# A change to a kernel

A Trainium2 kernel in raw Bass. Each change is traced through the code before it is run; then its result is given, and at the end why.

## The inputs

From the reference program:

~~~python
D_MODEL = 1024
BATCH = 1
SEQ = 512
DEPTH = 1
N_META = 16
D_SSD = D_MODEL
D_CONF = D_MODEL
D_MIX = D_SSD + D_CONF
SSD_HEADDIM = 64
SSD_HEADS = D_SSD // SSD_HEADDIM
SSD_GROUPS = 4
SSD_HPG = SSD_HEADS // SSD_GROUPS
SSD_STATE = 128
SSD_CONV = 4
SSD_CHUNK = 128
D_XBC = D_SSD + 2 * SSD_GROUPS * SSD_STATE
CONF_KERNEL = 31
D_IN = D_SSD + D_XBC + SSD_HEADS + 2 * D_CONF
PEER_HEADS = 8
PEER_NKEYS = 128
PEER_EXPERTS = PEER_NKEYS * PEER_NKEYS
PEER_DKEY = 256
PEER_TOPK = 16
PEER_BLOCK = 256
EPS = 1e-5
HEAD_DIM = 64
N_Q_HEADS = 8
N_KV_HEADS = 2
Q_REP = N_Q_HEADS // N_KV_HEADS
ATTN_WIDTH = N_Q_HEADS * HEAD_DIM
KV_WIDTH = N_KV_HEADS * HEAD_DIM
WINDOW = 128
ATTN_BLOCK = 128
N_GMLP_GROUPS = 8
GMLP_WIDTH = D_MODEL - ATTN_WIDTH
GMLP_GROUP_DIM = GMLP_WIDTH // N_GMLP_GROUPS
CHUNK = 128
MIX_WIDTH = ATTN_WIDTH + GMLP_WIDTH
IN_WIDTH = ATTN_WIDTH + 2 * KV_WIDTH + 2 * GMLP_WIDTH
N_EXPERTS = 32
TOP_K = 4
D_FF = D_MODEL
SWIGLU_LIMIT = 7.0
SWIGLU_ALPHA = 1.702
def setup_inputs(seed=0):
    out = dict(first_inputs(seed))
    for name, value in second_inputs(seed + 1).items():
        if name != "x":
            out[name + "_2"] = value
    return out
def setup_inputs(seed=0):
    import zlib
    import numpy as np
    out = dict(_drawn_inputs(seed))
    spreads = {}
    factors = {'ssd_conv_b': 2.778,
     'ssd_D': 10.657,
     'conf_conv_b': 3.146,
     'conf_ln_g': 2.779,
     'conf_ln_b': 5.152,
     'b_in_2': 3.62,
     'sinks_2': 49.815,
     'ln_v_g_2': 6.527,
     'ln_v_b_2': 24.121,
     'b_spatial_2': 4.153,
     'b_router_2': 4.347,
     'b_gate_2': 8.0,
     'b_up_2': 8.0,
     'b_down_2': 6.364,
     'ln2_b_2': 2.852,
     'ssd_norm_w': 2.751,
     'norm_ffn_w': 2.884,
     'b_out_2': 2.699}
    for name, (base, spread) in spreads.items():
        noise = np.random.default_rng([zlib.crc32(name.encode()), seed]).standard_normal(out[name].shape)
        drawn = base * np.exp(spread * noise) if base else spread * noise
        out[name] = __import__('jax').numpy.asarray(drawn.astype(out[name].dtype))
    for name, factor in factors.items():
        out[name] = (out[name] * factor).astype(out[name].dtype)
    return out
~~~

## The kernel

This version passes the check below. Parts that the changes do not touch are left out, as marked.

~~~python
from contextlib import ExitStack
import concourse.bass as bass
from concourse import mybir
F32 = mybir.dt.float32
F32R = mybir.dt.float32r
I32 = mybir.dt.int32
U32 = mybir.dt.uint32
BF16 = mybir.dt.bfloat16
ACT = mybir.ActivationFunctionType
ALU = mybir.AluOpType
AX = mybir.AxisListType
P = 128
D = 1024
KD = D // P
T = 512
M = T // P
META = 16
TA = T + META
# ... lines 19 to 30 left out
NK = 128
ds = bass.ds
def chained(eng, sem, start=0):
# ... lines 34 to 39 left out
class Stage:
    def __init__(self, nc, name):
        self.nc, self.name, self.ctx, self.sems = nc, name, ExitStack(), []
# ... lines 43 to 50 left out
    def sb(self, name, shape, dt=F32):
        return self.ctx.enter_context(self.nc.sbuf_tensor(f"{self.name}_{name}", shape, dt))
    def ps(self, name, shape, dt=F32):
        return self.ctx.enter_context(self.nc.psum_tensor(f"{self.name}_{name}", shape, dt))
    def sem(self, name):
        self.sems.append(self.nc.alloc_semaphore(f"{self.name}_{name}"))
        return self.sems[-1]
# ... lines 58 to 83 left out
def stage_norm_in(nc, c, a):
    with Stage(nc, "norm") as s:
# ... lines 86 to 95 left out
        squared, meaned, rooted, inverted, scaled = (s.sem(n) for n in ("squared", "meaned", "rooted", "inverted", "scaled"))
        turned, copied, high, low = (s.sem(n) for n in ("turned", "copied", "high", "low"))
# ... lines 98 to 101 left out
        with s.block() as block:
# ... lines 103 to 112 left out
            def _(act):
# ... lines 114 to 119 left out
                def scale(j, m):
# ... lines 121 to 177 left out
def stage_project(nc, c, a):
# ... lines 179 to 194 left out
    with Stage(nc, "proj") as s:
# ... lines 196 to 208 left out
        sg = spare[:, 0:2 * TA].rearrange("p (b t) -> p b t", b=2)
# ... lines 210 to 218 left out
        ps = s.ps("ps", [P, 8, 512])
# ... lines 220 to 224 left out
        sig, a_out, g_ready, conv_end, tapped, chain = (s.sem(n) for n in ("sig", "a_out", "g_ready", "conv_end", "tapped", "chain"))
# ... lines 226 to 240 left out
        with s.block() as block:
# ... lines 242 to 313 left out
            def _(act):
                def split(n):
                    act.wait_ge(w_in_sem[n % RING], 16 * (n // RING + 1))
                    act.activation(w_hi[:, n % RING, :, :], w[n % RING], ACT.Copy).then_inc(high, 1)
# ... lines 318 to 372 left out
            def _(dve):
# ... lines 374 to 404 left out
                def short_convs(x0):
                    last = {}
# ... lines 407 to 468 left out
def stage_ssd(nc, c, a):
    CH = M + 1
    with Stage(nc, "ssd") as s:
# ... lines 472 to 501 left out
        y_done, y_taken, st_done, s_ok = (s.sem(n) for n in ("y_done", "y_taken", "st_done", "s_ok"))
# ... lines 503 to 827 left out
        (res_in, used, done, y_high, w_high, y_low, w_low, evicted, squared, meaned, rooted, inverted) = (
            s.sem(n) for n in ("res_in", "used", "done", "y_high", "w_high", "y_low", "w_low", "evicted", "squared",
                               "meaned", "rooted", "inverted"))
# ... lines 831 to 907 left out
def stage_token_norm(nc, c, a, name, dst, dstT=None, centre=False, norm=True, row_w=None, row_b=None, col_w=None,
                     save=None, first=None):
    src = c.h
    with Stage(nc, name) as s:
        junk = s.sb("junk", [P, 2, D])
        rw = s.sb("rw", [P, D]) if row_w is not None else None
# ... lines 914 to 919 left out
        (w_in, summed, meaned, centred, squared, var, root, inv, scaled, turned, copied, saved, chain) = (
            s.sem(n) for n in ("w_in", "summed", "meaned", "centred", "squared", "var", "root", "inv", "scaled",
                               "turned", "copied", "saved", "chain"))
        n_w = 16 * sum(v is not None for v in (row_w, row_b, col_w))
        with s.block() as block:
# ... lines 925 to 956 left out
            def _(dve):
# ... lines 958 to 971 left out
                for m in range(M if norm else 0):
                    x = (dst if centre else src)[:, m, :]
                    if rw is None:
                        dve.tensor_scalar(dst[:, m, :], x, stat[:, 1, m:m + 1], None, ALU.mult).then_inc(scaled, 1)
                    else:
# ... lines 977 to 981 left out
                        ins.then_inc(scaled, 1)
                if dstT is None:
                    return
                for i in range(2 * M):
                    m, h = i // 2, i % 2
                    dve.wait_ge(turned, i + 1)
# ... lines 988 to 994 left out
                if first is not None:
                    dve.wait_ge(first_in, 16)
                    dve.wait_ge(scaled, 1)
                    step(dve.tensor_tensor(first[0], dst[:, 0, :], fw[:], ALU.mult))
            @block.tensor
            def _(pe):
                if dstT is None:
                    return
                for i in range(2 * M):
                    m, h = i // 2, i % 2
                    if h == 0 and norm:
                        pe.wait_ge(scaled, m + 1)
# ... lines 1007 to 1010 left out
                    t.then_inc(turned, 1)
NQ = 2 * PH
G = 4
TD = T - P
# ... lines 1015 to 1017 left out
STEPS = NK // 2
SCORED = 44
DIRECT = 4
def stage_retrieve(nc, c, a):
# ... lines 1022 to 1033 left out
    GROUPS_OF = SCORED // G
    with Stage(nc, "score") as s:
# ... lines 1036 to 1041 left out
        stash = s.sb("stash", [P, 2, G, TD])
# ... lines 1043 to 1058 left out
        H = s.ps("H", [P, H_BANKS, 512])
        s_ps = s.ps("s_ps", [P, 4, QT, NK])
# ... lines 1061 to 1066 stand in the diff
            s.sem(n) for n in ("keys_in", "s_done", "s_taken", "s_used", "chain", "centred",
                               "exped", "picks", "turned", "copied"))
# ... lines 1069 to 1076 left out
        def early_index(t):
            return order.index(("e", t))
        with s.block() as block:
            @block.sync
            def _(sp):
                def load(i):
                    kind, n = order[i]
                    sp.dma_start(w[:, i % R, :], wq_d[n] if kind == "q" else wd_d[DIRECT + n]).then_inc(w_in[i % R], 16)
                def save(g):
                    sp.wait_ge(taken, early_index(G * g + G - 1) + 1)
                    sp.dma_start(c.early[DIRECT + g * G:DIRECT + (g + 1) * G].rearrange("j p t -> p j t"), stash[:, g % 2, :, :]).then_inc(stashed[g % 2], 16)
# ... lines 1088 to 1090 left out
                saved = 0
                for i in range(R, TILES):
                    sp.wait_ge(w_l, i - R + 1)
                    load(i)
# ... lines 1095 to 1104 stand in the diff
                pool.wait_ge(w_l, 1)
                for i in range(1, TILES):
# ... lines 1107 to 1110 left out
            def _(pe):
# ... lines 1112 to 1120 left out
                def product(i):
# ... lines 1122 to 1125 left out
                    if i >= H_BANKS:
                        pe.wait_ge(taken, i - H_BANKS + 1)
# ... lines 1128 to 1133 left out
                def scores(u, i):
                    pe.wait_ge(taken, i - AFTER + 1)
# ... lines 1136 to 1146 left out
                for i in range(TILES):
# ... lines 1148 to 1150 left out
                    if i == turn_at:
                        pe.wait_ge(picks, UNITS)
                        pe.wait_ge(s_taken, 4 * UNITS)
                        for m in range(1, M):
                            for j in range(3):
                                t = pe.transpose(s_ps[:, m, j, :], pick[:, j, m, :], c.ident[:])
                            t.then_inc(turned, 1)
            @block.scalar
            def _(act):
                def split(i):
                    act.wait_ge(w_in[i % R], 16 * (i // R + 1))
                    act.activation(w_hi[:, i % R, :], w[:, i % R, :], ACT.Copy).then_inc(w_h, 1)
# ... lines 1163 to 1171 left out
                def evict(i):
                    kind, n = order[i]
                    act.wait_ge(done, i + 1)
                    if kind == "q":
                        if n >= QT:
                            act.wait_ge(s_done, 4 * (n // QT))
                        act.activation(q[:, n % QT, :], H[:, i % H_BANKS, :], ACT.Copy).then_inc(taken, 1)
                    else:
                        g = n // G
                        if g >= 2 and n % G == 0:
                            act.wait_ge(stashed[g % 2], 16 * (g // 2))
                        act.activation(stash[:, g % 2, n % G, :], H[:, i % H_BANKS, 0:TD], ACT.Gelu).then_inc(taken, 1)
# ... lines 1184 to 1205 left out
            def _(dve):
                step = chained(dve, chain)
                def scale(m):
# ... lines 1209 to 1251 left out
                for u in range(UNITS):
# ... lines 1253 to 1273 left out
                    row, col = (place[:, i, :, :].rearrange("p k h -> p h k") for i in range(2))
# ... lines 1275 to 1298 left out
def stage_gate_matrix(nc, c, a):
# ... lines 1300 to 1306 left out
    with Stage(nc, "gates") as s:
        hot = s.sb("hot", [P, R, 2, U, NK])
        out = s.sb("out", [P, 2, NK, TB])
        ps = s.ps("ps", [P, R, U, NK])
        minus = s.sb("minus", [P, TD])
        far = s.sb("far", [P, 2, NK])
        (weighed, g_done, taken, negated, spread, tented) = (s.sem(n) for n in (
            "weighed", "g_done", "taken", "negated", "spread", "tented"))
        saved = [s.sem(f"saved{b}") for b in range(2)]
# ... lines 1316 to 1324 left out
        stash = s.sb("stash", [P, 2, TD])
# ... lines 1326 to 1328 left out
        stashed = [s.sem(f"stashed{v}") for v in range(2)]
# ... lines 1330 to 1341 left out
        with s.block() as block:
# ... lines 1343 to 1374 left out
            def _(pe):
# ... lines 1376 to 1381 left out
                with pe.Fori(0, BATCHES) as b:
                    for g in range(per * R):
# ... lines 1384 to 1387 left out
                        pe.wait_ge(taken, n + 1)
# ... lines 1389 to 1409 left out
            def _(act):
                def early(t):
                    act.wait_ge(h_done, t + 1)
                    if 2 <= t < LOOPED:
                        act.wait_ge(stashed[t % 2], 16 * (t // 2))
                    if t == LOOPED:
                        act.wait_ge(saved[0], 16 * (BATCHES // 2))
                    act.activation(bent(t), H[:, t % 2, 0:TD], ACT.Gelu).then_inc(gelued, 1)
                def split(t):
                    if t < LOOPED + 2:
                        act.wait_ge(wd_in[t % 2], 16 * (t // 2 + 1))
                    else:
                        act.wait_ge(tail_in[t - LOOPED - 2], 16)
                    act.activation(wd_hi[:, t % 2, :], raw(t), ACT.Copy).then_inc(wd_h, 1)
                def distance(n):
                    if n >= 2:
                        act.wait_ge(tented, n - 1)
                    act.activation(far[:, n % 2, :], c.count[:], ACT.Abs, scale=-1.0,
                                   bias=c.idxT[:, 0, n * U + (U - 1):n * U + U]).then_inc(spread, 1)
                def tent(n):
                    at = n * U + (U - 1)
                    act.wait_ge(spread, n + 1)
                    act.activation(hot[:, n % R, 0, U - 1, :], far[:, n % 2, :], ACT.Relu, scale=minus[:, at:at + 1],
                                   bias=c.idxT[:, 2, at:at + 1]).then_inc(tented, 1)
                def take(b, g):
                    n = R * per * b + g
                    act.wait_ge(g_done, n + (R + 1))
                    act.activation(out[:, b % 2, :, g * U:g * U + U],
                                   ps[:, g % R, :, :].rearrange("p t i -> p i t"), ACT.Copy).then_inc(taken, 1)
# ... lines 1439 to 1442 left out
                act.sem_inc(taken, R)
                act.sem_inc(gelued, 2)
                act.wait_ge(negated, 1)
                distance(0)
# ... lines 1447 to 1453 stand in the diff
                    for g in range(per * R):
                        take(b, g)
                        if g == 0:
                            if b >= 1:
                                early(2 * b - 1)
                            split(2 * b + 1)
                        if g == 8:
                            early(2 * b)
                            split(2 * b + 2)
                early(LOOPED - 1)
                split(LOOPED + 1)
                for t in range(LOOPED, TILES):
                    early(t)
                    if t + 2 < TILES:
                        split(t + 2)
            @block.sync
            def _(sp):
# ... lines 1471 to 1476 left out
                def save(t):
                    sp.wait_ge(gelued, t + 3)
                    if t < LOOPED:
                        sp.dma_start(c.early[tile(t)], bent(t)).then_inc(stashed[t % 2], 16)
                    else:
                        sp.dma_start(c.early[tile(t)], bent(t)).then_inc(tail_saved, 16)
                load(0)
                load(1)
                for i in range(2):
                    sp.dma_start(c.wu[:, i, :, :], wu_d[2 * P * i:2 * P * i + 2 * P, D:2 * D].rearrange("(e p) n -> p e n", e=2)).then_inc(ahead, 16)
                    sp.dma_start(late[:, i, :], wd_d[STEPS + i]).then_inc(ahead, 16)
                for b in range(BATCHES):
# ... lines 1489 to 1493 left out
                    if b == BATCHES - 1:
                        sp.wait_ge(saved[0], 16 * (BATCHES // 2))
# ... lines 1496 to 1499 left out
                    sp.wait_ge(taken, R * per * (b + 1) + R)
                    sp.dma_start(c.gates[b], out[:, b % 2, :, :].rearrange("p i t -> p (i t)")).then_inc(saved[b % 2], 16)
                for t in range(LOOPED, KEPT):
                    save(t)
                for b in range(2):
                    sp.wait_ge(saved[b], 16 * (BATCHES // 2))
                    sp.wait_ge(stashed[b], 16 * BATCHES)
                sp.wait_ge(tail_saved, 16 * DIRECT)
                sp.wait_ge(ahead, 16 * 4)
def stage_peer_experts(nc, c, a):
# ... lines 1510 to 1513 left out
    with Stage(nc, "experts") as s:
        wd = c.hT[:].rearrange("p k t -> p (k t)").rearrange("p (j n) -> p j n", j=4)
        wu, hid = c.wu, c.hid
        wd_hi, wd_lo = (s.sb(f"wd_{n}", [P, 2, D], F32R) for n in ("hi", "lo"))
        wu_hi, wu_lo = (s.sb(f"wu_{n}", [P, 2, 2, D], F32R) for n in ("hi", "lo"))
        hid_hi, hid_lo = (s.sb(f"hid_{n}", [P, 2, TD], F32R) for n in ("hi", "lo"))
        new = s.sb("new", [P, 2, TD])
        new_hi, new_lo = (s.sb(f"new_{n}", [P, 2, TD], F32R) for n in ("hi", "lo"))
# ... lines 1522 to 1527 left out
        Y = s.ps("Y", [P, 6, 512])
# ... lines 1529 to 1534 stand in the diff
             "y_done", "slotted", "dotted", "pair_bent", "parted", "added", "paced", "summed", "squared"))
        with s.block() as block:
            @block.sync
            def _(sp):
# ... lines 1539 to 1541 left out
                def ahead(it, g, u, tail=0):
                    if tail <= 4:
                        sp.wait_ge(wd_l, it + 1)
                        sp.dma_start(wd[:, u % 4, :], wd_d[ds(it + (STEPS + 4), 1), :, :].rearrange("o p n -> p (o n)")).then_inc(wd_in[u % 4], 16)
                        sp.wait_ge(hid_l, it + 1)
                        sp.dma_start(hid[:, u % 4, :], c.early[ds(it + 4, 1), :, :].rearrange("o p t -> p (o t)")).then_inc(hid_in[u % 4], 16)
# ... lines 1548 to 1559 left out
                for i in range(2, 4):
                    sp.dma_start(wd[:, i, :], wd_d[STEPS + i]).then_inc(wd_in[i], 16)
                load_gt(1, 1)
                with sp.Fori(0, STEPS // U - 1) as r:
                    for u in range(U):
# ... lines 1565 to 1570 stand in the diff
            @block.gpsimd
            def _(pool):
                pool.sem_inc(added, 4)
                def gather(it, r, u, e):
                    n, v = 2 * u + e, (2 * u + e) % 4
                    pool.wait_ge(added, it * 2 + (e + 1))
# ... lines 1577 to 1583 left out
                with pool.Fori(0, STEPS // U) as r:
# ... lines 1585 to 1589 left out
            def _(pe):
                def late(it, u):
                    for k in range(KD):
                        hi, lo = wd_hi[:, u % 2, k * P:k * P + P], wd_lo[:, u % 2, k * P:k * P + P]
                        out = H[:, u % 2, 0:TD]
# ... lines 1595 to 1598 left out
                def up(e, u, hi, lo, first, last):
                    for y in range(6):
                        m, w = y // 2, slice(y % 2 * 512, y % 2 * 512 + 512)
                        h, l = hi[:, u % 2, m * P:m * P + P], lo[:, u % 2, m * P:m * P + P]
# ... lines 1603 to 1609 stand in the diff
                        if not first:
                            pe.wait_ge(gelued, it)
# ... lines 1612 to 1614 left out
                    up(0, u, hid_hi, hid_lo, first, False)
                    pe.wait_ge(wu_l, it * 2 + 2)
                    pe.wait_ge(new_l, it + 1)
                    up(1, u, new_hi, new_lo, False, last)
# ... lines 1619 to 1622 left out
                with pe.Fori(1, STEPS // U - 1) as r:
                    for u in range(U):
                        turn(pe.snap(r * U + u), u)
                for u in range(U):
                    turn(STEPS - U + u, u, last=(u == U - 1))
            @block.scalar
            def _(act):
# ... lines 1630 to 1634 left out
                def split_wu(nth, n, u, e):
                    act.wait_ge(wu_in[u % 2], nth)
                    if n is not None:
                        act.wait_ge(y_done, n)
                    act.activation(wu_hi[:, u % 2, e, :], wu[:, u % 2, e, :], ACT.Copy).then_inc(wu_h, 1)
                def split_hid(n, u):
                    act.wait_ge(gated, n)
                    act.activation(hid_hi[:, u % 2, :], hid[:, u % 4, :], ACT.Copy).then_inc(hid_h, 1)
                def bend(n, u):
                    act.wait_ge(h_done, n)
                    act.activation(new[:, u % 2, :], H[:, u % 2, 0:TD], ACT.Gelu).then_inc(gelued, 1)
# ... lines 1646 to 1680 left out
                for m in range(M):
                    if m == 0:
                        act.wait_ge(added, 2 * STEPS + 4)
# ... lines 1684 to 1687 left out
            def _(dve):
# ... lines 1689 to 1705 left out
                def low_hid(n, u):
                    dve.wait_ge(hid_h, n)
                    dve.tensor_tensor(hid_lo[:, u % 2, :], hid[:, u % 4, :], hid_hi[:, u % 2, :].bitcast(F32), ALU.subtract).then_inc(hid_l, 1)
# ... lines 1709 to 1720 left out
                def add(n, u, e):
                    if e == 0:
                        dve.wait_ge(parted, n)
                    dve.wait_ge(added, 2 * n + e + 2)
                    out = c.h[:, 0, :]
                    dve.scalar_tensor_tensor(out=out, in0=pair[:, (2 * u + e) % 4, D:2 * D], scalar=part[:, u % 2, e:e + 1],
                                             in1=out, op0=ALU.mult, op1=ALU.add).then_inc(added, 1)
                def turn(it, r, u, first=False, last=False, ends=False):
# ... lines 1729 to 1738 left out
                    if not last:
# ... lines 1740 to 1744 left out
                    if not last:
# ... lines 1746 to 1748 left out
                    if not last:
# ... lines 1750 to 1761 left out
                with dve.Fori(1, STEPS // U - 1) as r:
                    for u in range(U):
                        turn(dve.snap(r * U + u), r, u)
                for u in range(U):
                    turn(STEPS - U + u, STEPS // U - 1, u, last=(u == U - 1), ends=(u >= U - 2))
# ... lines 1767 to 1774 stand in the diff
AJ = 4
# ... lines 1776 to 1783 left out
LIMIT, SWIGLU = 7.0, 1.702
# ... lines 1785 to 1787 left out
def stage_project2(nc, c, a):
    WIDE, RAWS, RING = 256, 4, 2
    ORDER = ("gate", "gate", "kv", "q", "q", "u", "u")
    with Stage(nc, "proj2") as s:
# ... lines 1792 to 1796 left out
        lg = s.sb("lg", [P, 512])
        lb = s.sb("lb", [P, 512])
# ... lines 1799 to 1810 stand in the diff
        chans = ([(c.kT[:], 4), (vT[:], 5)] + [(c.qT[:, j, :], j) for j in range(AJ)]
                 + [(c.uT2[:, j, :], 6 + j) for j in range(4)])
        def raw(n):
            return first_piece(c, n) if n < 2 else w[:, n % RAWS, :, :]
        def tp(i):
            return ps[:, 4 + i % 4, :].rearrange("p (k t) -> p k t", k=4)
        def part(i):
            return slice(4 * (i % 2), 4 * (i % 2) + 4), slice(i // 2 * P, i // 2 * P + P)
# ... lines 1819 to 1825 stand in the diff
                    sp.dma_start(w[:, n % RAWS, :, :], a["w_in_2"][n].rearrange("p (k n) -> p k n", k=KD)).then_inc(w_in[n], 16)
                    if n == 2:
# ... lines 1828 to 1832 left out
            def _(pe):
# ... lines 1834 to 1838 left out
                def channel(n, i, at):
                    if i >= 3:
                        pe.wait_ge(taken, i - 2)
# ... lines 1842 to 1846 left out
                def turn(m):
                    pe.wait_ge(scaled, m + 1)
                    for h in range(2):
# ... lines 1850 to 1854 left out
                        mm.then_inc(turned, 1)
# ... lines 1856 to 1858 left out
                for n, kind in enumerate(ORDER):
# ... lines 1860 to 1875 left out
                    if n == 3:
                        pe.wait_ge(taken, 2)
# ... lines 1878 to 1881 left out
            def _(act):
                def split(n):
                    act.wait_ge(w_in[n], 16)
                    if n >= RING:
                        if ORDER[n - RING] == "gate":
                            act.wait_ge(g_done, M * (n - RING + 1))
                        else:
                            act.wait_ge(c_done, 2 * (n - RING - 1))
                    act.activation(w_hi[:, n % RING, :, :], raw(n), ACT.Copy).then_inc(w_high, 1)
                def take(i):
                    out, t = chans[i]
                    act.wait_ge(c_done, i + 1)
                    act.activation(out, ps[:, 5 + i % 3, :], ACT.Identity if i < 6 else ACT.Gelu_apprx_tanh,
                                   bias=cb[:, t:t + 1]).then_inc(taken, 1)
                def x_part(i):
                    ks, cols = part(i)
                    act.wait_ge(turned, i + 1)
                    act.activation(x_hi[:, ks, cols], tp(i), ACT.Copy).then_inc(x_high, 1)
                act.wait_ge(meaned, 1)
                act.activation(c.fin[:, 0:M], c.fin[:, 0:M], ACT.Sqrt).then_inc(rooted, 1)
# ... lines 1902 to 1909 left out
                for m in range(M):
                    act.wait_ge(added, m + 1)
# ... lines 1912 to 1927 left out
            def _(dve):
# ... lines 1929 to 1933 left out
                def scale(m):
                    dve.scalar_tensor_tensor(out=c.h[:, m, :], in0=c.h[:, m, :], scalar=c.fin[:, m:m + 1], in1=rw[:],
                                             op0=ALU.mult, op1=ALU.mult).then_inc(scaled, 1)
# ... lines 1937 to 1941 left out
                dve.tensor_scalar(rstd, rstd, 1.0 / D, EPS, ALU.mult, ALU.add).then_inc(meaned, 1)
                dve.wait_ge(rooted, 1)
                step(dve.reciprocal(rstd, rstd))
                dve.wait_ge(rw_in, 16)
# ... lines 1946 to 1950 left out
                scale(2)
                x_part(2)
                x_part(3)
                scale(3)
# ... lines 1955 to 1959 left out
                for m in range(M):
                    dve.wait_ge(g_done, M + m + 1)
                    dve.tensor_tensor(c.gtok[:, m, :], ps[:, m, :], rb[:, P:P + 512], ALU.add).then_inc(added, 1)
# ... lines 1963 to 1977 left out
                step(dve.tensor_tensor(g3, g3, var_.unsqueeze(2).to_broadcast([P, M * GG, 64]), ALU.mult))
                low(6)
                step(dve.tensor_tensor(c.gtok[:], c.gtok[:], lg[:].unsqueeze(1).to_broadcast([P, M, 512]), ALU.mult))
                step(dve.tensor_tensor(c.gtok[:], c.gtok[:], lb[:].unsqueeze(1).to_broadcast([P, M, 512]), ALU.add))
                dve.wait_ge(v_done, 1)
                dve.tensor_copy(c.vtok[:], ps[:, 4, :].rearrange("p (m d) -> p m d", m=M)).then_inc(added, 1)
def stage_attention(nc, c, a):
    W2 = 2 * P
    UNITS = M * AJ // 2
    DEEP = 3
    with Stage(nc, "attn") as s:
        mask = s.sb("mask", [P, W2])
        sink = s.sb("sink", [P, 2, AJ])
# ... lines 1991 to 1998 left out
        (masked, sink_in, ws_in, bs_in, s_done, maxed, exped, probs, chain, turned, pt_ok, o_done, o_taken, s_read,
         g_done, g_taken, ws_ok, bb_in, pre_ok) = (s.sem(n) for n in (
             "masked", "sink_in", "ws_in", "bs_in", "s_done", "maxed", "exped", "probs", "chain", "turned", "pt_ok",
# ... lines 2002 to 2006 left out
        with s.block() as block:
# ... lines 2008 to 2029 left out
            def _(pe):
# ... lines 2031 to 2040 left out
                def turn(i):
                    n, _ = unit(i)
                    pe.wait_ge(probs, i + 1)
                    for j in range(2):
# ... lines 2045 to 2050 left out
                        x.then_inc(turned, 1)
# ... lines 2052 to 2084 left out
            def _(act):
# ... lines 2086 to 2093 left out
                def copies(i):
                    if i >= 2:
                        act.wait_ge(o_done, i - 1)
                    for j in range(2):
                        act.wait_ge(turned, 2 * i + j + 1)
# ... lines 2099 to 2102 left out
                def outs(i):
                    n, j0 = unit(i)
                    act.wait_ge(o_done, i + 1)
                    act.activation(c.mixT[:, j0:j0 + 2, n * P:n * P + P], O[:, 0, 0:2, :], ACT.Copy).then_inc(o_taken, 1)
# ... lines 2107 to 2115 left out
            def _(dve):
                step = chained(dve, chain)
                def maxes(i):
# ... lines 2119 to 2122 left out
                    if i >= DEEP:
                        dve.wait_ge(turned, 2 * (i - DEEP) + 2)
# ... lines 2125 to 2167 left out
CHUNK = 512
RAW = 4
AHEAD = 3
def chunk_view(w, q):
    return w.rearrange("p (k n) -> p k n", n=CHUNK if q < 4 else D)
# ... lines 2173 to 2176 left out
def stage_mix_route(nc, c, a):
# ... lines 2178 to 2180 left out
    with Stage(nc, "route") as s:
        s.sems += [c.pair_in]
        w_hi = s.sb("w_hi", [P, RING, 2, D], F32R)
        w_lo = s.sb("w_lo", [P, RING, 2, D], F32R)
        y_hi = s.sb("y_hi", [P, RING, 2, T], F32R)
        y_lo = s.sb("y_lo", [P, RING, 2, T], F32R)
        bb = s.sb("bb", [P, D])
        gain = s.sb("gain", [P, D])
        shift = s.sb("shift", [P, D])
        mean = s.sb("mean", [P, M])
        rstd = s.sb("rstd", [P, M])
        warm = s.sb("warm", [P, 1])
# ... lines 2193 to 2228 left out
        (gain_in, wr_in, br_in, bd_in, bias_in, cleared, made, used, done, y_high, w_high, y_low, w_low,
         bias_high, bd_high, chain, summed, centred, squared, var, root, scaled, saved) = (s.sem(n) for n in (
# ... lines 2231 to 2252 left out
        with s.block() as block:
            @block.sync
            def _(sp):
# ... lines 2256 to 2273 left out
                for m in range(M):
                    sp.wait_ge(scaled, m + 1)
                    sp.dma_start(tokens(c.h_rows)[:, m, :], c.h[:, m, :]).then_inc(saved, 16)
# ... lines 2277 to 2416 left out
            def _(dve):
# ... lines 2418 to 2443 left out
                def scale(m):
# ... lines 2445 to 2534 left out
def stage_experts(nc, c, a, out):
# ... lines 2536 to 2538 left out
    PIECE = KD * CHUNK // 2
    STARTED = 2 * RAW
    with Stage(nc, "moe") as s:
        raw = c.raw
        s.sems += c.ahead + c.gathered
# ... lines 2544 to 2548 left out
        x_hi = s.sb("x_hi", [P, KD, P], F32R)
        x_lo = s.sb("x_lo", [P, KD, P], F32R)
        ga = s.sb("ga", [P, CHUNK])
        up = s.sb("up", [P, CHUNK])
        sg = s.sb("sg", [P, CHUNK])
        hid = s.sb("hid", [P, CHUNK])
        hid_hi = s.sb("hid_hi", [P, KD, P], F32R)
        hid_lo = s.sb("hid_lo", [P, KD, P], F32R)
        last = s.sb("last", [P, 3], I32)
        source = s.sb("source", [P, 2], I32)
        token = s.sb("token", [P, M])
# ... lines 2560 to 2563 left out
        GU = s.ps("GU", [P, 4, CHUNK])
        Y = s.ps("Y", [P, 2, CHUNK])
        X = s.ps("X", [P, 2, 4, P])
        loaded = [[s.sem(f"loaded{m}{k}") for k in range(EK)] for m in range(M)]
        (zero_ok, last_ok, all_stored, gain_in, last_high, last_low, token_ok, hot_ok, chain, added, paired, folded, ready,
         summed, centred, squared, var, root, finished, saved) = (s.sem(n) for n in (
             "zero_ok", "last_ok", "all_stored", "gain_in", "last_high", "last_low", "token_ok", "hot_ok", "chain", "added",
             "paired", "folded", "ready", "summed", "centred", "squared", "var", "root", "finished", "saved"))
# ... lines 2572 to 2574 left out
        last_gate = last[:, 2:3].bitcast(F32)
# ... lines 2576 to 2578 left out
        (slotted, filed, paced, picked, x_done, x_high, x_low, w_high, w_low, piece_done,
         g_ok, sig, h_chain, h_ok, turned, h_high, h_low, y_ok, stored) = (s.sem(n) for n in (
             "slotted", "filed", "paced", "picked", "x_done", "x_high", "x_low", "w_high", "w_low",
             "piece_done", "g_ok", "sig", "h_chain", "h_ok", "turned", "h_high", "h_low", "y_ok", "stored"))
# ... lines 2583 to 2613 left out
        with s.block() as block:
# ... lines 2615 to 2713 left out
            def _(pe):
# ... lines 2715 to 2721 left out
                def turn_hidden(j, half):
# ... lines 2723 to 2725 left out
                    t.then_inc(turned, 1)
# ... lines 2727 to 2774 left out
                def last_block(m):
                    for h in range(2):
                        pe.matmul(total(m, h), token_hot[:, m, :], last_hi[:, h * CHUNK:(h + 1) * CHUNK], start=False, stop=False)
                        pe.matmul(total(m, h), token_hot[:, m, :], last_lo[:, h * CHUNK:(h + 1) * CHUNK], start=False, stop=False)
# ... lines 2779 to 2786 left out
                for m in range(M):
                    pe.wait_ge(loaded[m][3], 16)
                    for h in range(2):
                        pe.matmul(total(m, h), c.ident[:], pair_row(m, 3)[:, h * CHUNK:(h + 1) * CHUNK], start=False, stop=False)
                    pe.wait_ge(paired, m + 1)
                    for h in range(2):
                        mm = pe.matmul(total(m, h), c.ident[:], pair_row(m, 1)[:, h * CHUNK:(h + 1) * CHUNK],
# ... lines 2794 to 2796 left out
            def _(act):
# ... lines 2798 to 2805 left out
                def x_part(nth):
                    act.wait_ge(x_done, nth + 1)
                    act.activation(x_hi[:, 0:4, :], X[:, 0, :, :], ACT.Copy)
                    act.activation(x_hi[:, 4:8, :], X[:, 1, :, :], ACT.Copy).then_inc(x_high, 1)
                def sigmoid(j, half):
                    act.wait_ge(g_ok, j * 2 + (half + 1))
                    act.activation(sg[:], ga[:], ACT.Sigmoid, scale=SWIGLU).then_inc(sig, 1)
                def hidden(j, half):
                    act.wait_ge(turned, j * 2 + (half + 1))
                    act.activation(h_split(hid_hi, half), h_turned(half), ACT.Copy).then_inc(h_high, 1)
                act.sem_inc(y_ok, 1)
# ... lines 2817 to 2820 left out
                def block_of(it, u):
                    j = it * 2 + u
                    with act.If(j < n):
# ... lines 2824 to 2834 left out
                        with act.If(j + 1 < n):
# ... lines 2836 to 2841 left out
                            for b in range(2):
                                ins = act.activation(y[:, u, b * CHUNK:(b + 1) * CHUNK], Y[:, b, :], ACT.Copy,
                                                     scale=slot[:, u, 2:3].bitcast(F32))
# ... lines 2845 to 2852 left out
                for b in range(2):
                    act.activation(last_hi[:, b * CHUNK:(b + 1) * CHUNK], Y[:, b, :], ACT.Copy,
                                   scale=last_gate).then_inc(last_high, 1)
# ... lines 2856 to 2864 left out
            def _(dve):
# ... lines 2866 to 2879 left out
                def gate(j, half):
                    dve.wait_ge(piece_done, j * PIECES + (4 * half + 2))
                    dve.tensor_scalar(ga[:], GU[:, 2 * half, :], LIMIT, None, ALU.min).then_inc(g_ok, 1)
                def unit(j, half):
                    dve.wait_ge(piece_done, j * PIECES + (4 * half + 4))
                    dve.tensor_scalar(up[:], GU[:, 2 * half + 1, :], LIMIT, -LIMIT, ALU.min, ALU.max).then_inc(h_chain, 1)
                    dve.wait_ge(sig, j * 2 + (half + 1))
                    dve.tensor_tensor(ga[:], ga[:], sg[:], ALU.mult).then_inc(h_chain, 1)
                    dve.wait_ge(h_chain, j * 4 + (2 * half + 2))
                    dve.scalar_tensor_tensor(out=hid[:], in0=up[:], scalar=1.0, in1=ga[:],
                                             op0=ALU.add, op1=ALU.mult).then_inc(h_ok, 1)
                def hidden(j, half):
                    dve.wait_ge(h_high, j * 2 + (half + 1))
                    dve.tensor_tensor(h_split(hid_lo, half), h_turned(half), h_split(hid_hi, half).bitcast(F32),
                                      ALU.subtract).then_inc(h_low, 1)
# ... lines 2895 to 2928 left out
                def first_row(m):
                    h = c.h[:, m, :]
                    dve.wait_ge(loaded[m][0], 16)
                    dve.scalar_tensor_tensor(out=h, in0=h, scalar=ALPHA, in1=pair_row(m, 0), op0=ALU.mult,
                                             op1=ALU.add).then_inc(added, 1)
                def other_rows(m):
                    h = c.h[:, m, :]
                    dve.wait_ge(folded, m + 1)
                    dve.wait_ge(added, m + 1)
# ... lines 2938 to 2944 left out
                def scale(m):
# ... lines 2946 to 2963 left out
                for m in range(M):
                    other_rows(m)
                    if m >= 1:
                        scale(m - 1)
                    centre(m)
                scale(M - 1)
def program(nc, a, out):
    with ExitStack() as ctx:
# ... lines 2972 to 2974 left out
        with ExitStack() as mixed:
            c.yT = c.sb(mixed, "yT", [P, 2 * KD, T])
            with ExitStack() as front:
                c.front(front)
                c.w_in = [nc.alloc_semaphore(f"w_in{i}") for i in range(4)]
# ... lines 2980 to 2984 left out
                c.out_in = [nc.alloc_semaphore(f"out_in{k}") for k in range(OUT_AHEAD)]
                stage_ssd(nc, c, a)
            c.tile_in = [nc.alloc_semaphore(f"tile_in{i}") for i in range(TILES_AHEAD)]
            c.ffn_in = nc.alloc_semaphore("ffn_in")
            stage_out_proj(nc, c, a)
        with ExitStack() as peer:
            c.peer(peer)
            c.split(peer)
            stage_retrieve(nc, c, a)
# ... lines 2994 to 3005 stand in the diff
            spare = c.hT[:].rearrange("p k t -> p (k t)")
            c.out_pair = spare[:, 0:2 * D].rearrange("p (j n) -> p j n", j=2)
# ... lines 3008 to 3013 left out
class Common:
# ... lines 3015 to 3021 left out
    def sb(self, ctx, name, shape, dt=F32):
        return ctx.enter_context(self.nc.sbuf_tensor(f"all_{name}", shape, dt))
    def stream(self, ctx):
        self.h = self.sb(ctx, "h", [P, M, D])
        self.hT = self.sb(ctx, "hT", [P, KD, T])
        self.fin = self.sb(ctx, "fin", [P, M + 1])
        self.rms = self.sb(ctx, "rms", [P, M + 1])
    def peer(self, ctx):
        self.idxT = self.sb(ctx, "idxT", [P, 3, TD])
        self.x_first = self.sb(ctx, "x_first", [P, D])
        self.pair_id = self.sb(ctx, "pair_id", [P, PAIRS], U32)
        self.pair_gate = self.sb(ctx, "pair_gate", [P, PAIRS])
        self.early = self.nc.dram_tensor("peer_early", [STEPS, P, TD], F32, kind="Internal").ap()
        self.gates = self.nc.dram_tensor("peer_gates", [BATCHES, NK, NK * TB], F32, kind="Internal").ap()
    def split(self, ctx):
        self.x_hi = self.sb(ctx, "x_hi", [P, KD, T], F32R)
        self.x_lo = self.sb(ctx, "x_lo", [P, KD, T], F32R)
    def second(self, ctx):
        self.qT = self.sb(ctx, "qT", [P, AJ, T])
        self.kT = self.sb(ctx, "kT", [P, T])
        self.uT2 = self.sb(ctx, "uT2", [P, 4, T])
        self.vtok = self.sb(ctx, "vtok", [P, M, P])
        self.gtok = self.sb(ctx, "gtok", [P, M, 512])
    def routed(self, ctx):
        self.ahead = [self.nc.alloc_semaphore(f"ahead{q}") for q in range(AHEAD)]
        self.raw = ([self.sb(ctx, f"raw{i}", [P, KD * CHUNK])[:] for i in range(RAW - 1)]
# ... lines 3048 to 3050 left out
        self.gathered = [self.nc.alloc_semaphore(f"gathered{i}") for i in range(2)]
        self.slot = self.sb(ctx, "slot", [P, 2, 3], I32)
        pairs = self.mixT[:].rearrange("p (s b k) t -> p s b (k t)", s=2, b=2)
# ... lines 3054 to 3127 left out
~~~

## The check

Each version is built for the chip and then run in the instruction-level simulator with its race detector on. The run must end, and the outputs must be finite and agree with the reference within bounds. A version can fail by a data race, a semaphore race, a deadlock, NaN or inf, wrong values, a read of memory that it has not written, or a refusal by the build. The simulator fills memory that was never written with NaN and refuses most reads of bytes that still belong to an earlier tile.

## Change 1, to the kernel above

~~~diff
--- before.py
+++ after.py
@@ -1061,6 +1061,7 @@
         w_in = c.tile_in + [s.sem("w_in")]
         s.sems += c.tile_in + [c.ffn_in]
         stashed = [s.sem(f"stashed{b}") for b in range(2)]
+        last_saved = s.sem("last_saved")
         w_h, w_l, done, taken = (s.sem(n) for n in ("w_h", "w_l", "done", "taken"))
         normed, x_turned, x_high, x_low = (s.sem(n) for n in ("normed", "x_turned", "x_high", "x_low"))
         (keys_in, s_done, s_taken, s_used, chain, centred, exped, picks, turned, copied) = (
@@ -1095,10 +1096,14 @@
                     if saved < GROUPS_OF and early_index(G * saved + G - 1) + R + 1 <= i:
                         save(saved)
                         saved += 1
-                for g in range(saved, GROUPS_OF):
+                for g in range(saved, GROUPS_OF - 1):
                     save(g)
+                for t in range(G * (GROUPS_OF - 1), SCORED):
+                    sp.wait_ge(taken, early_index(t) + 1)
+                    sp.dma_start(c.early[DIRECT + t], stash[:, (GROUPS_OF - 1) % 2, t % G, :]).then_inc(last_saved, 16)
                 for b in range(2):
-                    sp.wait_ge(stashed[b], 16 * ((GROUPS_OF + 1 - b) // 2))
+                    sp.wait_ge(stashed[b], 16 * ((GROUPS_OF - b) // 2))
+                sp.wait_ge(last_saved, 16 * G)
             @block.gpsimd
             def _(pool):
                 pool.wait_ge(x_low, 2 * M)
@@ -1447,7 +1452,8 @@
                 for n in range(R):
                     distance(n + 1)
                     tent(n)
-                split(0)
+                    if n == 1:
+                        split(0)
                 for b in range(BATCHES):
                     if b >= 2:
                         act.wait_ge(saved[b % 2], 16 * (b // 2))
@@ -1529,6 +1535,7 @@
         H = s.ps("H", [P, 2, 512])
         wd_in, hid_in, paired = ([s.sem(f"{n}{i}") for i in range(4)] for n in ("wd_in", "hid_in", "paired"))
         wu_in, gt_in = ([s.sem(f"{n}{i}") for i in range(2)] for n in ("wu_in", "gt_in"))
+        y_last = s.sem("y_last")
         (wd_h, wd_l, wu_h, wu_l, hid_h, hid_l, new_h, new_l, h_done, gelued, gated, weighed, y_done, slotted, dotted,
          pair_bent, parted, added, paced, summed, squared) = (s.sem(n) for n in (
              "wd_h", "wd_l", "wu_h", "wu_l", "hid_h", "hid_l", "new_h", "new_l", "h_done", "gelued", "gated", "weighed",
@@ -1565,6 +1572,7 @@
                         ahead(sp.snap(r * U + u), sp.snap(r * (U // 2) + (2 + u // 2)), u)
                 for u in range(U):
                     ahead(STEPS - U + u, (STEPS - U) // 2 + 2 + u // 2, u, tail=u + 1)
+                sp.dma_start(c.final_row, a["norm_final_w"].to_broadcast([P, D])).then_inc(c.row_in, 16)
                 for n in range(2):
                     sp.wait_ge(wd_l, STEPS - 2 + 2 * n)
                     sp.dma_start(first_piece(c, n), a["w_in_2"][n].rearrange("p (k n) -> p k n", k=KD)).then_inc(c.piece_in[n], 16)
@@ -1603,7 +1611,10 @@
                         pe.matmul(Y[:, y, :], h, wu_hi[:, u % 2, e, w], start=first, stop=False)
                         pe.matmul(Y[:, y, :], h, wu_lo[:, u % 2, e, w], start=False, stop=False)
                         mm = pe.matmul(Y[:, y, :], l, wu_hi[:, u % 2, e, w], start=False, stop=last)
-                    mm.then_inc(y_done, 1)
+                        if last and y % 2 == 1:
+                            mm.then_inc(y_last, 1)
+                    if not last:
+                        mm.then_inc(y_done, 1)
                 def turn(it, u, first=False, last=False):
                     if not last:
                         pe.wait_ge(wd_l, it + 2)
@@ -1767,8 +1778,8 @@
                 share(STEPS - 1, STEPS, U - 1)
                 add(STEPS, U - 1, 0)
                 add(STEPS, U - 1, 1)
-                dve.wait_ge(y_done, 2 * STEPS)
                 for m in range(1, M):
+                    dve.wait_ge(y_last, m)
                     out = c.h[:, m, :]
                     dve.tensor_tensor(out, out, Y[:, 2 * m - 2:2 * m, :].rearrange("p y n -> p (y n)"), ALU.add).then_inc(summed, 1)
 AH = 8
@@ -1799,12 +1810,13 @@
         sq = s.sb("sq", [P, M, GG, 64])
         stat = s.sb("stat", [P, 2, M, GG])
         ps = s.ps("ps", [P, 8, 512])
-        rw = s.sb("rw", [P, D])
+        rw = c.final_row
         vT = s.sb("vT", [P, T])
         w_in = c.piece_in + [s.sem(f"w_in{n}") for n in range(2, len(ORDER))]
-        s.sems += c.piece_in
-        rw_in, meaned, rooted, scaled, turned = (
-            s.sem(n) for n in ("rw_in", "meaned", "rooted", "scaled", "turned"))
+        s.sems += c.piece_in + [c.row_in]
+        rw_in = c.row_in
+        s.sems += [c.row_in]
+        meaned, rooted, scaled, turned = (s.sem(n) for n in ("meaned", "rooted", "scaled", "turned"))
         (cb_in, rb_in, x_high, x_low, w_high, w_low, v_done, g_done, c_done, taken, added, gelued, chain, root,
          var) = (s.sem(n) for n in ("cb_in", "rb_in", "x_high", "x_low", "w_high", "w_low", "v_done", "g_done",
                                     "c_done", "taken", "added", "gelued", "chain", "root", "var"))
@@ -1819,7 +1831,6 @@
         with s.block() as block:
             @block.sync
             def _(sp):
-                sp.dma_start(rw[:], a["norm_final_w"].to_broadcast([P, D])).then_inc(rw_in, 16)
                 for n in range(2, len(ORDER)):
                     if n >= 2 + RAWS:
                         sp.wait_ge(w_low, n - RAWS + 1)
@@ -2994,12 +3005,15 @@
             c.wu = c.sb(peer, "wu", [P, 2, 2, D])
             c.hid = c.sb(peer, "hid", [P, 4, TD])
             c.piece_in = [nc.alloc_semaphore(f"piece_in{n}") for n in range(2)]
+            c.row_in = nc.alloc_semaphore("row_in")
+            c.final_row = c.idxT[:].rearrange("p j t -> p (j t)")[:, 0:D]
             stage_gate_matrix(nc, c, a)
             stage_peer_experts(nc, c, a)
         second_block(nc, c, a, out)
 def second_block(nc, c, a, out):
     with ExitStack() as moe:
         c.mixT = c.sb(moe, "mixT", [P, KD, T])
+        c.final_row = c.mixT[:].rearrange("p k t -> p (k t)")[:, 0:D]
         with ExitStack() as mix:
             c.second(mix)
             c.pair_in = nc.alloc_semaphore("pair_in")
~~~

### Trace

1. The diff, hunk by hunk.
 - Score semaphores: adds `last_saved`.
 - Score sync tail: group 10 is stored tile by tile out of `stash`; the waits on `stashed[b]` change, and one on `last_saved` is added.
 - Gates, scalar prologue: `split(0)` moves inside the loop, after `tent(1)`.
 - Experts: adds `y_last`. A DMA of `norm_final_w` goes into `c.final_row`, counted on `c.row_in`. In `up`, the last call increments `y_last` per pair of banks and no longer `y_done`. The vector tail waits on `y_last` per m.
 - Project2: `rw` becomes `c.final_row`; `rw_in` becomes `c.row_in`, which is put in `s.sems` twice; the local load is removed.
 - Program: `row_in` is allocated, and `final_row` is a view of `idxT`. In `second_block`, `final_row` is a view of `mixT`.

2. Score counts. GROUPS_OF = 44 // 4 = 11, so groups run 0 to 10 and slot 0 takes groups 0, 2, 4, 6, 8, 10. The old waits were 16·6 and 16·5. Without group 10, slot 0 has five stores and slot 1 has five. The new expression gives (11 − 0)//2 = 5 and (11 − 1)//2 = 5, so 80 and 80. The counts agree.

3. Does the evict of group 10 still get its release? `act.wait_ge(stashed[g % 2], 16 * (g // 2))` at g = 10 asks for 80 on `stashed[0]`: groups 0, 2, 4, 6 and 8. All five still go through `save`. The sync queue issues group 8's store after `taken` for tile 35, which does not depend on group 10. No cycle arises.

4. Tail stores: t = 40 to 43, slots `stash[:, 0, 0..3, :]`, each after `taken >= early_index(t) + 1`. That increment comes from the scalar instruction that wrote the tile. Later evicts write other t in the slot, which are disjoint bytes. The destination `c.early[44..47]` is [P, TD], the same shape as the slice. Four DMAs share `last_saved`, but the only wait is for 64, which is all of them; the partial-count hazard the Trainium skill describes on its DMA page needs a wait on a smaller value, and there is none.

5. Could the main loop already have saved group 10? It needs `early_index(43) + R + 1 <= i < TILES`. The build of `order` is left out. The old final loop existed to store what remained, and the tiles at the end of the order are the ones that cannot meet this bound. Nothing printed shows group 10 going early.

6. Gates: `split(0)` waits `wd_in[0] >= 16`, given by `load(0)`, which sync issues at the start of its list. Its write goes to `wd_hi[:, 0, :]`, first use in this stage. Does the move need R ≥ 2? With R = 1 it would vanish. R's line is left out. `hot` and `ps` are rings of R, and the loop `take(b, g)` has a `g == 8` branch within `per * R` trips. The later trips `distance(n + 1)`, n ≥ 1, wait `tented >= n`, which the same engine has already issued in `tent(n - 1)`. Moving the split ahead of them adds no circular wait.

7. Experts, `up`. Per turn it is called with e = 0, last False, then e = 1. For every turn before the final one, both calls end with one `y_done`, on y = 5. On the final turn e = 0 gives `y_done` once and e = 1 gives `y_last` on y = 1, 3, 5. Totals: `y_done` 2·64 − 1 = 127, `y_last` 3. The old vector wait for 128 is removed in the same diff. The other printed user, `split_wu`, waits `y_done` at n to reuse a two-slot ring, so it asks only about earlier turns. No printed wait needs 128.

8. Vector tail: m = 1 waits `y_last >= 1`, after the third matmul of y = 1, and reads Y banks 0 and 1. The tensor engine may then be writing banks 2 to 5. `Y` is [P, 6, 512] in fp32, so each y is one 2 KiB bank. The Trainium skill states that matmuls complete in program order, so bank 0 is finished too. m = 2 reads banks 2 and 3 after 2; m = 3 reads banks 4 and 5 after 3. No bank is shared with a running write, and only one input of `tensor_tensor` is in PSUM. `c.h[:, m, :]` for m ≥ 1 is not the row that `add` updates, which is m = 0.

9. The early row load. Destination: `idxT` flattened, 3·384 = 1152 fp32 per partition, the first 1024 taken; the bounds hold. Who still reads `idxT`? In the printed lines, `distance` and `tent` in the gate stage, which ends before the expert stage. The printed expert lines use `pair`, `part`, `hid`, `wu`; none names `idxT`. The DMA needs no further wait.

10. Who writes the bytes that project2 reads? It reads `c.final_row` after `second_block` rebinds it to `mixT[:, 0:D]`, under another tensor name. `idxT` is the first tensor of the `peer` stack. `mixT` is the first tensor of the `moe` stack, opened after `peer` has closed. Both start from the same level, with `h`, `hT`, `fin` and `rms` below and `yT` released earlier. With scoped allocation both begin at the same byte, so the row lands in the first 4 KiB of `mixT`.

11. Does anything overwrite that part before the read? The printed writer of `mixT` is `outs` in attention, a later stage. `out_pair` lies in `hT`. Project2's own buffers are separate tensors above `mixT`. The read in `scale` follows `dve.wait_ge(rw_in, 16)`, now `row_in`, which reaches 16 when the whole row has landed. A DMA still in flight at the stage boundary is covered by that wait. This is ordered across the rename.

12. The semaphore `row_in` is allocated before the gate stage and is not in the expert stage's `sems`, so that stage's end does not clear it. Project2 holds it twice in `s.sems`. What the stage's exit does with the list is left out. A double clear of the same semaphore after the block leaves zero either way. If the release refuses or re-lists a repeated number, the build would refuse it or a later stage would share a semaphore. The printed lines do not decide this.

13. `rw[:]` on an access pattern is plain slicing and gives [P, D] in SBUF, legal as `in1`. The removed sync load has no wait attached, and the sync loop from n = 2 stands alone.

14. Weighing. The counts in score, the per-bank release in experts and the moved split all close. The riskiest new access is the read of `mixT[:, 0:D]` for bytes written under `idxT`; `dve.wait_ge(rw_in, 16)` and the matching first positions in the two stacks close it. The repeated `c.row_in` in `s.sems` stays the open doubt. The forecast is a pass, with a refusal by the build next in likelihood.

Verdict before the run: it passes the check (chance of passing: 62 in 100).

### Result

The version read memory that it had not written, or went out of bounds.

~~~text
RuntimeError: Attempt to read data for sbuf tensor all_mixT (id: 123) accessed memory that's potentially conflicting with
  - all_idxT (line 3037, 
~~~

## Trying a fix

Steps 10 and 11 rested on this address match. The message, cut after "line 3037", refuses the read of `all_mixT` (id 123) because its bytes are still those of `all_idxT`: matching first positions do not carry the row across the rename. One tensor must stay open from the load through project2.

~~~diff
--- before.py
+++ after.py
@@ -1816,5 +1816,4 @@
         s.sems += c.piece_in + [c.row_in]
         rw_in = c.row_in
-        s.sems += [c.row_in]
         meaned, rooted, scaled, turned = (s.sem(n) for n in ("meaned", "rooted", "scaled", "turned"))
         (cb_in, rb_in, x_high, x_low, w_high, w_low, v_done, g_done, c_done, taken, added, gelued, chain, root,
@@ -2197,5 +2196,5 @@
         y_lo = s.sb("y_lo", [P, RING, 2, T], F32R)
         bb = s.sb("bb", [P, D])
-        gain = s.sb("gain", [P, D])
+        gain = c.final_row
         shift = s.sb("shift", [P, D])
         mean = s.sb("mean", [P, M])
@@ -2560,6 +2559,6 @@
         x_hi = s.sb("x_hi", [P, KD, P], F32R)
         x_lo = s.sb("x_lo", [P, KD, P], F32R)
-        ga = s.sb("ga", [P, CHUNK])
-        up = s.sb("up", [P, CHUNK])
+        ga = c.final_row[:, 0:CHUNK]
+        up = c.final_row[:, CHUNK:2 * CHUNK]
         sg = s.sb("sg", [P, CHUNK])
         hid = s.sb("hid", [P, CHUNK])
@@ -2999,4 +2998,5 @@
             c.ffn_in = nc.alloc_semaphore("ffn_in")
             stage_out_proj(nc, c, a)
+        c.idxT = c.sb(ctx, "idxT", [P, 3, TD])
         with ExitStack() as peer:
             c.peer(peer)
@@ -3014,5 +3014,4 @@
     with ExitStack() as moe:
         c.mixT = c.sb(moe, "mixT", [P, KD, T])
-        c.final_row = c.mixT[:].rearrange("p k t -> p (k t)")[:, 0:D]
         with ExitStack() as mix:
             c.second(mix)
@@ -3042,5 +3041,4 @@
         self.rms = self.sb(ctx, "rms", [P, M + 1])
     def peer(self, ctx):
-        self.idxT = self.sb(ctx, "idxT", [P, 3, TD])
         self.x_first = self.sb(ctx, "x_first", [P, D])
         self.pair_id = self.sb(ctx, "pair_id", [P, PAIRS], U32)
~~~

The row is written and read through `idxT`, which now stays open in `ctx`, so no read crosses a rename. Keeping it costs 4.5 KiB per partition in the second block; project2 already lost its 4 KiB `rw`, and `gain`, then `ga` and `up`, take over the same 4 KiB, leaving 0.5 KiB extra. `row_in` is listed once. The remaining risks are a full partition, or a left-out line that treats those views differently. A pass is likelier than not. Chance of passing: 77 in 100.

The patched version passed the check.

The patched version passed, though not run on a chip. It cures the fault: `idxT`, now allocated in `ctx`, spans load and read, and no wait was added. It gives up 4.5 KiB per partition held through the second block, less 4 KiB in the stages where `rw`, `gain`, or `ga` and `up` lie in it. The 0.5 KiB named above therefore does not hold in `stage_attention`, where the patch reuses nothing and all 4.5 KiB are extra. No run tested that reuse alone; whether it was needed is not shown. That every partition had room for it was a guess at left-out lines.

## Why change 1 failed

The rule is in the check's own text: the simulator refuses most reads of bytes that still belong to an earlier tile. A wait on `row_in` orders the load before the read, but does not make another tensor the owner of the bytes.

Before the change, project2 allocated `rw` itself and its own sync queue loaded it, so one allocation covered both.

Whether a chip would be harmed is unclear. It has no notion of tensor names, so the row would be right if both tensors start at one address and no line left out writes those bytes in between. The message as printed gives no offsets. In that case the patch changes only which tensor owns the row's bytes, and not the values that a chip would read. Not run on a chip.

The trace in hindsight. Step 10 had the failing place in hand and closed it wrongly: "With scoped allocation both begin at the same byte, so the row lands in the first 4 KiB of `mixT`." It took equal addresses, themselves unproved, as enough for a valid read. The two separate `c.sb` calls in two stacks should have sent the reader to the check's sentence on earlier tiles.

Step 11 repeated the error. It looked for a later overwriter and ended on "This is ordered across the rename", though order was not what was in question. Step 14 then rested the pass on these two steps.

The doubt in step 12, the second `c.row_in` in `s.sems`, did not stop the build, since the failing version reached the simulator. The patched version lists the semaphore once. The counts recheck: 80 and 80 on `stashed`, 64 on `last_saved`, 127 on `y_done` and 3 on `y_last`.

To carry over. When a prefetch is written through one scoped tensor and read through a later tensor laid over the same bytes, check that a single allocation spans both the write and the read. A semaphore and matching addresses do not satisfy a checker that follows ownership.
